# A change to a kernel

A Trainium2 kernel in raw Bass. Each change is traced through the code before it is run; then its result is given, and at the end why.

## The inputs

From the reference program:

~~~python
D_MODEL = 1024
BATCH = 1
SEQ = 256
DEPTH = 2
CTX_LEN = 256
GRID_W = 64
Q_BLOCK = 128
ROPE_THETA = 10000.0
EPS = 1e-6
F_GROUPS = 4
F_GROUP_DIM = 128
F_WIDTH = F_GROUPS * F_GROUP_DIM
MLA_HEADS = 8
MLA_Q_RANK = 256
MLA_KV_RANK = 256
MLA_NOPE_DIM = 64
MLA_ROPE_DIM = 32
MLA_QK_DIM = MLA_NOPE_DIM + MLA_ROPE_DIM
MLA_V_DIM = 64
MLA_WIDTH = MLA_HEADS * MLA_V_DIM
GQA_HEADS = 8
GQA_KV_HEADS = 2
GQA_GROUP = GQA_HEADS // GQA_KV_HEADS
GQA_HEAD_DIM = 64
GQA_WIDTH = GQA_HEADS * GQA_HEAD_DIM
GQA_KV_WIDTH = GQA_KV_HEADS * GQA_HEAD_DIM
N_BRANCHES = 3
D_FF = 4 * D_MODEL
N_MOD = 6
KV_COLS = MLA_KV_RANK + MLA_ROPE_DIM + 2 * GQA_KV_WIDTH
KV_SPLITS = (MLA_KV_RANK, MLA_KV_RANK + MLA_ROPE_DIM, MLA_KV_RANK + MLA_ROPE_DIM + GQA_KV_WIDTH)
REST_SPLITS = (F_WIDTH, F_WIDTH + MLA_Q_RANK, F_WIDTH + MLA_Q_RANK + GQA_WIDTH)
IN_COLS = KV_COLS + F_WIDTH + MLA_Q_RANK + GQA_WIDTH + N_BRANCHES * D_MODEL
DEPTH_2 = 1
CHUNK = 64
D_MIX = D_MODEL
LRU_HEADS = 4
def setup_inputs(seed=0):
    out = dict(first_inputs(seed))
    for name, value in second_inputs(seed + 1).items():
        if name != "x":
            out[name + "_2"] = value
    return out
def setup_inputs(seed=0):
    import zlib
    import numpy as np
    out = dict(_drawn_inputs(seed))
    spreads = {}
    factors = {'ctx': 2.986,
     'b_ada': 2.872,
     'b_gate': 8.0,
     'mla_q_g': 8.0,
     'mla_kv_g': 8.0,
     'w_uq': 4.127,
     'w_uk': 5.531,
     'gqa_q_g': 8.0,
     'gqa_k_g': 8.0,
     'lru_ba_2': 8.0,
     'lru_bx_2': 8.0,
     'lru_norm_g_2': 4.645,
     'fox_qnorm_g_2': 3.783,
     'fox_knorm_g_2': 6.41,
     'fox_norm_g_2': 3.734,
     'rwkv_w2_2': 8.0,
     'rwkv_a0_2': 5.802,
     'rwkv_kk_2': 8.0,
     'rwkv_ka_2': 3.376,
     'rwkv_ln_g_2': 8.0,
     'rwkv_ln_b_2': 8.0,
     'norm2_g_2': 4.392,
     'router_gb_2': 8.0,
     'router_eb_2': 8.0}
    for name, (base, spread) in spreads.items():
        noise = np.random.default_rng([zlib.crc32(name.encode()), seed]).standard_normal(out[name].shape)
        drawn = base * np.exp(spread * noise) if base else spread * noise
        out[name] = __import__('jax').numpy.asarray(drawn.astype(out[name].dtype))
    for name, factor in factors.items():
        out[name] = (out[name] * factor).astype(out[name].dtype)
    return out
~~~

## The kernel

This version passes the check below. Parts that the changes do not touch are left out, as marked.

~~~python
from contextlib import ExitStack
import numpy as np
import concourse.bass as bass
from concourse import mybir
F32 = mybir.dt.float32
F32R = mybir.dt.float32r
ALU = mybir.AluOpType
ACT = mybir.ActivationFunctionType
AX = mybir.AxisListType
EXP_LN = "natural_log_exp_and_others"
SIGMOID = "sigmoid_and_others"
P = 128
D = 1024
KT = D // P
S = 256
# ... lines 16 to 20 left out
HEADS = 8
SCALE_M = 96 ** -0.5
SCALE_G = 64 ** -0.5
# ... lines 24 to 65 left out
    before = 0
# ... lines 67 to 119 left out
        self.bank, self.turn = bank, turn
# ... lines 121 to 132 left out
def attention_items(l):
    out = []
    for branch in ("m", "g"):
        for q in range(tiles_of(l)):
            for h in range(HEADS):
                out.append((branch, q, h, 0, 512) if q < 2 else (branch, q, h, S, S))
    return out
FOX_ITEMS = [("x", q, h, 0, P * (q + 1)) for q in range(2) for h in range(HEADS)]
# ... lines 141 to 152 left out
    n, tiles = len(items), 0
# ... lines 154 to 164 left out
def plan_jobs():
    p = Plan()
    for l in range(DEPTH):
# ... lines 168 to 191 left out
        for b in range(2):
            p.add(l, "qr", b)
# ... lines 194 to 198 left out
        for b in range(2):
            p.add(l, "rot", f"qr{b}")
        plan_attention(p, (l, "att"), attention_items(l))
# ... lines 202 to 236 left out
    plan_attention(p, "fox", FOX_ITEMS)
# ... lines 238 to 245 left out
    for j in range(6):
        for x in ("T1", "X", "XT"):
            if x == "X" and j == 5:
# ... lines 249 to 280 left out
def build(nc, stream, columns, const1, const2, x, ctx_in, ln_rows, out):
    plan = plan_jobs()
    with ExitStack() as ctx:
# ... lines 284 to 303 left out
        big = sb("big", NFF * 512)
# ... lines 305 to 311 left out
        stat = sb("stat", 224)
# ... lines 313 to 331 left out
        psum = ctx.enter_context(nc.psum_tensor("psum", [P, BANKS, 512], F32))
        def c(name, rows=slice(0, P)):
            at, n = C1[name]
            return c1[rows, at:at + n]
        def cols(name, i=0, n=1):
            at = COL[name][0] + i
            return col[:, at:at + n]
# ... lines 339 to 347 left out
        qg = slots(11, 4)
        qr = slots(15, 2)
        vm = slots(17, 4)
        out_g = slots(17, 4)
        o_tok = slots(21, 2)
        probs = slots(23, 3)
        probs_t = view(work, 23 * 512, 2, 512)
# ... lines 355 to 357 left out
        qn = feat[:, 0:4]
# ... lines 359 to 367 left out
        def k2(name, rows=slice(0, P)):
            at, n = C2[name]
            return c2[rows, at:at + n]
# ... lines 371 to 379 left out
        probs2 = more(3, S)
        probs_t2 = more(2, S)
        o_tok2 = more(2, 512)
# ... lines 383 to 405 left out
        def probs_sq(s):
            return dft_mid[:, s] if s < 4 else qr[:, 0]
# ... lines 408 to 418 left out
        m8, gq8 = stat[:, 216:218], stat[:, 218:219]
# ... lines 420 to 422 left out
        tiles_started = sem("tiles_started")
        bank_full = [sem(f"bank_full{i}") for i in range(BANKS)]
        bank_free = [sem(f"bank_free{i}") for i in range(BANKS)]
# ... lines 426 to 448 left out
        neg_max = sem("neg_max")
# ... lines 450 to 468 left out
        def claim(pe, job):
            if job.turn:
                pe.wait_ge(bank_free[job.bank], job.turn)
        def first_item(tag):
            return sum(len(attention_items(l)) for l in range(tag[0]))
# ... lines 474 to 508 left out
        def _(pe):
# ... lines 510 to 535 left out
            def feature_blocks(n, names, tag, tokens, ready):
                for b, name in enumerate(names):
                    s = step_of(n) + 2 * b
                    job = plan[tag, name]
                    claim(pe, job)
# ... lines 541 to 549 left out
                                if t == 0 and k == 0:
                                    started(s, mm)
                        mm[1].then_inc(split_started, 1)
                        mm = mm[2]
                    else:
# ... lines 555 to 568 stand in the diff
                    for t in range(tiles):
                        claim(pe, plan[(*tag, half, t)])
                    for g in range(per):
                        w = tile(n + half * per + g)
                        for t in range(tiles):
# ... lines 574 to 582 left out
            def split_token_major(n, tag, tiles, kt, lhs, ready=None):
                s = step_of(n)
                for half in range(2):
                    for t in range(tiles):
                        claim(pe, plan[(*tag, half, t)])
                    for k in range(kt):
                        take(s)
                        if ready and half == 0:
                            pe.wait_ge(relu_free, ready + k)
# ... lines 592 to 600 left out
            def attention(tag, items, S_mm, v_of, probs, probs_t, o_tok):
                n = len(items)
                for i in range(n + 5):
                    if i < n:
                        job = plan[tag, "S", i]
                        claim(pe, job)
                        S_mm(items[i], psum[:, job.bank, 0:items[i][4]]).then_inc(bank_full[job.bank], 1)
                    if 2 <= i < n + 2:
                        job = plan[tag, "T", i - 2]
                        claim(pe, job)
                        if tag == "fox":
# ... lines 612 to 614 left out
                        for k in range(items[i - 2][4] // P):
                            mm = pe.transpose(psum[:, job.bank, k * P:k * P + P],
                                              probs[:, (i - 2) % 3, k * P:k * P + P], ident)
                        mm.then_inc(bank_full[job.bank], 1)
                    if 3 <= i < n + 3:
                        branch, q, h, first, keys = items[i - 3]
                        job = plan[tag, "O", (i - 3) // HEADS]
                        if h == 0:
                            claim(pe, job)
                        freed(pe, plan[tag, "T", i - 3])
                        for k in range(keys // P):
                            p = probs_t[:, (i - 3) % 2, k * P:k * P + P]
                            v = v_of(branch, first // P + k, h)
                            if tag == "fox":
# ... lines 629 to 637 left out
                    if tag != "fox" and ada_sums_at(tag[0], i) is not None:
                        chunk, streams = ada_sums_at(tag[0], i), tiles_of(tag[0]) // 2
                        job = plan[tag, "ada", chunk]
                        claim(pe, job)
# ... lines 642 to 648 left out
                    if tag == "fox" and i >= HEADS + 4 and (i - HEADS - 4) % HEADS == 0:
                        t = (i - HEADS - 4) // HEADS
                        job = plan[tag, "OT", t]
                        claim(pe, job)
                        pe.wait_ge(b2["onorm"], t + 1)
                        for b in range(4):
                            mm = pe.transpose(psum[:, job.bank, b * P:b * P + P],
                                              o_tok[:, t % 2, b * P:b * P + P], ident)
                        mm.then_inc(bank_full[job.bank], 1)
            def one(job, lhs, rhs, n, wait=None):
                claim(pe, job)
# ... lines 660 to 670 left out
            for l in range(DEPTH):
# ... lines 672 to 676 left out
                claim(pe, job)
                def ada_chunks(i, later):
                    for chunk in range(2):
                        rows = plan[l, "ada rows", chunk]
                        if later:
                            pe.wait_ge(bank_free[rows.bank], i + (rows.turn + 1))
                        else:
                            claim(pe, rows)
                        for half in range(2):
                            m = L + T_ADA + 2 * chunk + half
                            pe.wait_ge(tile_loaded[m % RING], 16 * i + 16 * (m // RING + 1 + later))
                            for k in range(4):
                                mm = pe.matmul(psum[0:2, rows.bank, :], silu_c[:, 4 * half + k],
# ... lines 690 to 693 left out
                        mm.then_inc(bank_full[rows.bank], 1)
                    for chunk in range(2):
                        rows = plan[l, "ada rows", chunk]
                        pe.wait_ge(bank_free[rows.bank], i + (rows.turn + 1 + later))
# ... lines 698 to 708 left out
                claim(pe, plan[l, "ss", "ckv"])
# ... lines 710 to 714 left out
                for s, name in enumerate(["kg"] + [f"qg{b}" for b in range(4)]):
                    pe.wait_ge(squares_ready, 7 * l + 3 + s)
                    one(plan[l, "ss", name], [bones], [probs_sq(s)[:, 0:512 if s == 0 else T]], 512 if s == 0 else T)
# ... lines 718 to 723 left out
                base = 7 * l
                pe.wait_ge(normed, base + 7)
                one(plan[l, "rot", "kr"], [c("rot32")], [kr[:, 0:S]], S)
                one(plan[l, "rot", "kg"], [c("rot64")], [kg[:, 0:S]], S)
                for b in range(4):
                    one(plan[l, "rot", f"qg{b}"], [c("rot64")], [qg[:, b, 0:S]], S)
                w = tile(L + T_UP)
                for b in range(4):
                    job = plan[l, "kn", b]
                    claim(pe, job)
# ... lines 734 to 743 left out
                for b in range(6):
                    job = plan[l, "qn", b] if b < 4 else plan[l, "qr", b - 4]
                    claim(pe, job)
# ... lines 747 to 752 left out
                for s in range(n // 2):
                    for g in range(4):
                        job = plan[l, "dft1", s, g]
                        claim(pe, job)
# ... lines 757 to 766 left out
                for b in range(2):
                    freed(pe, plan[l, "qr", b])
                    one(plan[l, "rot", f"qr{b}"], [c("rot32")], [qr[:, b, 0:S]], S)
                def S_mm(item, o):
# ... lines 771 to 773 left out
                    if branch == "m":
                        r = slice(64 * (h % 2), 64 * (h % 2) + 64)
                        pe.matmul(o, qn[r, h // 2, t], kn[r, h // 2, a], start=True, stop=False)
                        r = slice(32 * (h % 4), 32 * (h % 4) + 32)
                        return pe.matmul(o, qr[r, h // 4, t], kr[r, a], start=False, stop=True,
                                         tile_position=(32 * (h % 4), 0))
                    r = slice(64 * (h // 4), 64 * (h // 4) + 64)
                    return pe.matmul(o, qg[r, h % 4, t], kg[r, a], start=True, stop=True)
# ... lines 782 to 786 left out
                for b in range(4):
                    freed(pe, plan[l, "kn", b])
                    freed(pe, plan[l, "vm", b])
                    freed(pe, plan[l, "qn", b])
                attention((l, "att"), attention_items(l), S_mm, v_of, probs, probs_t, o_tok)
# ... lines 792 to 794 left out
                freed(pe, plan[(l, "att"), "O", 2 * n - 1])
                freed(pe, plan[(l, "att"), "O", 2 * n - 2])
                for b in range(KT):
                    w = tile(L + T_BR + b)
                    for r, src in enumerate((f_in, out_m, out_g)):
                        job = plan[l, "branch", b, r]
                        claim(pe, job)
# ... lines 802 to 829 left out
            for t in range(2):
                claim(pe, plan["b2", "v", t])
# ... lines 832 to 845 left out
            for name, w in (("r", "wa"), ("i", "wx")):
                job = plan["lru", name]
                claim(pe, job)
# ... lines 849 to 853 left out
            for name, r in (("w", slice(0, 32)), ("a", slice(32, 64)), ("g", slice(64, 128))):
                job = plan["rwkv", name]
                claim(pe, job)
# ... lines 857 to 880 left out
            attention("fox", FOX_ITEMS, S_fox, lambda branch, k, h: v2[:, k, h * 64:h * 64 + 64],
                      probs2, probs_t2, o_tok2)
# ... lines 883 to 887 left out
            for name, src in (("Btok", Bm), ("Ktok", Km), ("Vtok", pm[:, 4:6])):
                job = plan["rwkv", name]
                claim(pe, job)
# ... lines 891 to 895 left out
            for name, src in (("BR", Bm), ("KR", Km)):
                for m in range(4):
                    job = plan["rwkv", name, m]
                    claim(pe, job)
# ... lines 900 to 911 left out
            claim(pe, job)
# ... lines 913 to 917 left out
            for j in range(6):
                pe.wait_ge(b2["lev"], j + 1)
                for half in range(2):
                    job = plan["rwkv", "T1", j, half]
                    claim(pe, job)
                    if j:
                        freed(pe, plan["rwkv", "X", j - 1, half])
# ... lines 925 to 928 left out
                for what in ("X", "XT"):
                    if what == "X" and j == 5:
                        continue
                    for half in range(2):
                        freed(pe, plan["rwkv", "T1", j, half])
                        job = plan["rwkv", what, j, half]
                        claim(pe, job)
# ... lines 936 to 944 left out
            for x in range(4):
                claim(pe, plan["rwkv", "O", x])
            for cc in range(4):
                t, r = cc // 2, slice(64 * (cc % 2), 64 * (cc % 2) + 64)
                old = state[cc % 2]
                if cc:
                    pe.wait_ge(b2["ST"], cc)
                    for h in (0, 2, 1, 3):
                        job = plan["rwkv", "U", cc, h % 2]
                        if h < 2:
                            claim(pe, job)
# ... lines 956 to 963 left out
                claim(pe, job)
# ... lines 965 to 970 left out
                if cc < 3:
                    job = plan["rwkv", "ST", cc]
                    claim(pe, job)
# ... lines 974 to 1006 left out
            for t in range(2):
                freed(pe, plan["fox", "OT", t])
# ... lines 1009 to 1013 left out
            claim(pe, job)
# ... lines 1015 to 1030 left out
            def down(s, e, ready, last=False, i=0, per=0):
                pe.wait_ge(b2["hid"], ready)
# ... lines 1033 to 1048 left out
            gate_up(m0, 0, lambda job: claim(pe, job))
            job = plan["combT",]
            claim(pe, job)
# ... lines 1052 to 1057 left out
            for e in range(8):
                job = plan["comb", e]
                claim(pe, job)
# ... lines 1061 to 1065 left out
            for half in range(2):
                for t in range(2):
                    job = plan["moe", half, t]
                    claim(pe, job)
# ... lines 1070 to 1076 left out
            for e in range(12, 16):
                s = m0 + 8 + 12 * e
                if e < 15:
                    gate_up(s, e + 1, lambda job: claim(pe, job))
# ... lines 1081 to 1084 left out
        def _(dve):
            count = {"post": 0, "rms": 0, "rows": 0, "items": 0, "feat": 0}
# ... lines 1087 to 1092 left out
            def half_stats(t, half):
                dve.bn_stats(stat[:, t * 12 + half * 6:t * 12 + half * 6 + 6],
                             resid[:, t, half * 512:half * 512 + 512])
            def mean_variance(t):
                dve.drain()
                return dve.bn_aggr(stat[:, 48 + 2 * t:50 + 2 * t], stat[:, t * 12:t * 12 + 12])
# ... lines 1099 to 1102 left out
            def layer_norm_rows(tiles):
                base = count["post"]
                dve.wait_ge(rows_in, 16 * (count["rows"] + 1))
                for t in range(tiles):
                    dve.wait_ge(post_rstd, base + t + 1)
                    dve.scalar_tensor_tensor(resid[:, t], resid[:, t], stat[:, 48 + 2 * t:49 + 2 * t],
                                             lnr[:, 0], ALU.subtract, ALU.mult)
                    dve.drain()
                    ins = dve.scalar_tensor_tensor(resid[:, t], resid[:, t], stat[:, 56 + t:57 + t],
                                                   lnr[:, 1], ALU.mult, ALU.add)
                    if t == tiles - 1:
                        ins.then_inc(rows_used, 1)
                    dve.drain()
                count["post"] += tiles
                count["rows"] += 1
            def norm_tokens(tiles):
                for t in range(tiles):
                    stats(t)
                    dve.drain()
                    dve.tensor_scalar(stat[:, 204 + t:205 + t], stat[:, 48 + 2 * t:49 + 2 * t], -1.0, None,
                                      ALU.mult).then_inc(stats_ready, 1)
            def rms_tokens():
                base = count["rms"]
                for t in range(2):
                    dve.wait_ge(rstd_ready, base + t + 1)
                    dve.tensor_scalar(xn[:, t], resid[:, t], stat[:, 56 + t:57 + t], None,
# ... lines 1129 to 1143 left out
            def modulated(tag, tiles, shift, scale, low):
                def of(x, job, k):
                    for v in range(tiles // 2):
                        ins = dve.tensor_scalar(x[:, v * S:v * S + S], psum[:, job.bank, v * S:v * S + S],
                                                mod[:, scale * KT + k, v:v + 1], mod[:, shift * KT + k, v:v + 1],
                                                ALU.mult, ALU.add)
                    return ins
# ... lines 1151 to 1158 left out
            def residual(tag, half, tiles, scale=ALPHA, last=True):
                for t in range(tiles):
# ... lines 1161 to 1166 left out
                    dve.scalar_tensor_tensor(resid[:, t, hs], resid[:, t, hs], scale, exact[t % 2],
# ... lines 1168 to 1176 left out
            def ada_part(l, k):
# ... lines 1178 to 1182 left out
                for v in range(tiles_of(l) // 2):
                    a = ada_sum[chunk % 2][:, v]
                    if kk:
                        ins = dve.scalar_tensor_tensor(a, w, silu_c[:, kk, v:v + 1], a, ALU.mult, ALU.add)
                    else:
                        ins = dve.tensor_scalar(a, w, silu_c[:, kk, v:v + 1], None, ALU.mult)
                    if k % 4 == 0 and v == 0:
                        ins.then_inc(tiles_started, 1)
                if kk == KT - 1:
                    ins.then_inc(ada_partial, 1)
# ... lines 1193 to 1197 left out
                                  cols(f"b_ada{l}", at, 4).unsqueeze(2).to_broadcast([P, 4, streams]),
                                  ALU.add).then_inc(bank_free[job.bank], 1)
            def gain_diagonals(l, w):
                for v in range(tiles_of(l) // 2):
                    dve.tensor_tensor(diag[w][:, v].rearrange("p (k f) -> p k f", f=P),
# ... lines 1203 to 1218 stand in the diff
                    if 2 <= i < n + 2 and copied_by_dve(tag, i - 2):
                        job = plan[tag, "T", i - 2]
                        full(dve, job)
                        keys = items[i - 2][4]
                        dve.tensor_copy(probs_t[:, i % 2, 0:keys], psum[:, job.bank, 0:keys])\
                            .then_inc(bank_free[job.bank], 1)
                    if tag != "fox" and 1 <= i <= n:
                        freed(dve, plan[tag, "S", i - 1])
                        dve.reciprocal(stat[:, 192 + (i - 1) % 8:193 + (i - 1) % 8],
                                       stat[:, 127 + i:128 + i]).then_inc(sum_inverse, 1)
# ... lines 1229 to 1236 stand in the diff
                        dve.wait_ge(b2["fox_rstd"], t + 1)
                        dve.tensor_scalar(o_tok[:, t % 2], o_tok[:, t % 2], stat[:, 212 + t:213 + t], None,
                                          ALU.mult).then_inc(b2["onorm"], 1)
                    if tag == "fox" and i >= HEADS + 2 and (i - HEADS - 2) % HEADS == 0:
                        t = (i - HEADS - 2) // HEADS
                        job, r = plan[tag, "O", t], 192 + 8 * (t % 2)
                        freed(dve, plan[tag, "S", HEADS * t + HEADS - 1])
                        dve.reciprocal(stat[:, r:r + HEADS], stat[:, 128 + HEADS * t:128 + HEADS * t + HEADS])
                        full(dve, job)
                        dve.drain()
                        dve.tensor_tensor(o_tok[:, t % 2].rearrange("p (h v) -> p h v", v=64),
                                          psum[:, job.bank, :].rearrange("p (h v) -> p h v", v=64),
                                          stat[:, r:r + HEADS].unsqueeze(2).to_broadcast([P, HEADS, 64]),
                                          ALU.mult).then_inc(bank_free[job.bank], 1)
                count["items"] += n
# ... lines 1252 to 1254 left out
            dve.tensor_scalar(stat[:, 16:32], stat[:, 0:16], 1.0, None, ALU.add)
            dve.drain()
            dve.reciprocal(stat[:, 32:48], stat[:, 16:32])
            dve.drain()
            dve.tensor_tensor(silu_c.rearrange("p k v -> p v k"), cc16.rearrange("p (v k) -> p v k", v=2),
                              stat[:, 32:48].rearrange("p (v k) -> p v k", v=2), ALU.mult).then_inc(silu_ready, 1)
            dve.nop().then_inc(relu_free, 2)
            dve.wait_ge(x_in, 32)
            for l in range(DEPTH):
# ... lines 1264 to 1276 left out
                modulated((l, "h1"), 4, 0, 1, feat_lo)
                for name, to in (("ckv0", ckv[:, 0]), ("ckv1", ckv[:, 1]), ("kr", kr), ("kg", kg),
                                 ("cq0", cq[:, 0]), ("cq1", cq[:, 1]), ("qg0", qg[:, 0]),
                                 ("qg1", qg[:, 1]), ("qg2", qg[:, 2]), ("qg3", qg[:, 3])):
                    job, w = plan[l, name], T if "q" in name else 512
# ... lines 1282 to 1298 stand in the diff
                with dve.Fori(0, GATE_BLOCKS // BANKS - 1) as i:
                    for j in range(16):
                        low_part(s_gate + 16 + j, i, 16)
                split.next = s_gate + 2 * GATE_BLOCKS
                dve.drain()
                rope(plan[l, "rot", "kr"], kr, "cos32", "sin32", 0)
                rope(plan[l, "rot", "kg"], kg, "cos64", "sin64", 1)
                for b in range(4):
                    rope(plan[l, "rot", f"qg{b}"], qg[:, b], "cos64", "sin64", 2 + b)
# ... lines 1308 to 1313 left out
                        job = plan[l, "dft2", s, g]
                        full(dve, job)
                        dve.tensor_copy(f_in[:, g, s * S:s * S + S], psum[:, job.bank, 0:S])\
                            .then_inc(bank_free[job.bank], 1)
                dve.drain()
# ... lines 1319 to 1326 stand in the diff
                    for r in range(3):
                        job, g = plan[l, "branch", b, r], gates[:, r * KT + b, 0:T]
                        full(dve, job)
                        freed(dve, plan[l, "gate", r * KT + b])
                        dve.tensor_tensor(g, psum[:, job.bank, 0:T], g, ALU.mult)\
# ... lines 1332 to 1393 left out
            for j in (2, 1, 0):
                dve.drain()
                d = 3 - j
                for b in range(2):
                    ins = dve.scalar_tensor_tensor(lru[0][:, b, d:], f2[:, b, 0:S - d],
                                                   cols("conv_w", 4 * b + j), lru[0][:, b, d:],
                                                   ALU.mult, ALU.add)
            ins.then_inc(b2["xc"], 1)
# ... lines 1402 to 1405 left out
            for b in range(7):
                ins = dve.scalar_tensor_tensor(pm[:, b], pm[:, b], cols("mu", b), pc[:, b], ALU.mult, ALU.add)
            ins.then_inc(b2["mixed"], 1)
# ... lines 1409 to 1415 left out
            dve.tensor_scalar(gq8, cols("fox_q_g"), SCALE_G, None, ALU.mult)
# ... lines 1417 to 1430 left out
            dve.tensor_scalar(m8, stat[:, 220:222], -8.0, None, ALU.mult)
            dve.drain()
            freed(dve, plan["lru", "r"])
            for b in range(2):
                ins = dve.tensor_scalar(lru[1][:, b], lru[1][:, b], m8[:, b:b + 1], None, ALU.mult)
            ins.then_inc(b2["log_a"], 1)
# ... lines 1437 to 1456 left out
            for s in range(8):
                a = f2[:, 4 + s]
                dve.wait_ge(b2["rsq"], s + 1)
                dve.scalar_tensor_tensor(a, a, gq8 if s < 4 else cols("fox_k_g"), sq2(s), ALU.mult,
# ... lines 1461 to 1483 left out
            dve.tensor_tensor(Bm, rw["kk"], rw["a"], ALU.mult)
            dve.tensor_tensor(A, rw["kk"], rw["ld"], ALU.mult)
            dve.tensor_tensor(Km, Km, rw["Wi"], ALU.mult)
            dve.drain()
            dve.tensor_tensor(Bm, Bm, rw["Wi"], ALU.mult)
# ... lines 1489 to 1495 stand in the diff
                .then_inc(bank_free[job.bank], 1)
            dve.wait_ge(b2["y_rstd"], 1)
            for b in range(2):
                dve.scalar_tensor_tensor(y_t[:, b], lru[1][:, b], cols("lru_norm_g", b), lru[0][:, 0],
                                         ALU.mult, ALU.mult)
            for name, to in (("Btok", Btok), ("Ktok", Ktok), ("Vtok", Vtok)):
                job = plan["rwkv", name]
                full(dve, job)
                dve.tensor_copy(flat(to), psum[:, job.bank, :]).then_inc(bank_free[job.bank], 1)
            for name, to in (("BR", BR), ("KR", KR)):
                for m in range(4):
# ... lines 1507 to 1509 left out
                    dve.tensor_tensor(to[:, at:at + 3:2], psum[:, job.bank, :].rearrange("p (a b) -> p a b", b=S),
# ... lines 1511 to 1515 left out
            for j in range(6):
                for what, to in (("X", inv_x), ("XT", inv_xt)):
                    if what == "X" and j == 5:
                        continue
                    for half in range(2):
                        job, v = plan["rwkv", what, j, half], flat(to[:, 4 * half:4 * half + 4])
# ... lines 1522 to 1613 left out
            def first_max(v, top):
                eq, best, hot = new(2, 4), new(2), new(2, 4)
                dve.reduce_max(top, v, AX.X)
# ... lines 1617 to 1621 left out
                dve.reduce_max(best, eq, AX.X)
# ... lines 1623 to 1638 left out
            dve.tensor_reduce(el, prod.rearrange("p t (g e) -> p t e g", e=4), AX.X, ALU.add)
# ... lines 1640 to 1649 left out
            dve.tensor_reduce(g_sum, g_exp, AX.X, ALU.add)
# ... lines 1651 to 1664 left out
            for t in range(2):
                ins = dve.tensor_tensor(comb16[:, t].rearrange("p (g e) -> p g e", e=4), sel16[t],
                                        hot1[:, t].unsqueeze(1).to_broadcast([P, 4, 4]), ALU.mult)
            ins.then_inc(b2["comb"], 1)
# ... lines 1669 to 1701 left out
        def _(act):
            count = {"post": 0, "stats": 0, "items": 0, "feat": 0}
            def high_part(s, i=0, per=0):
# ... lines 1705 to 1708 left out
                act.activation(w_hi[:, s % SPLIT_BUFFERS], ring(m % RING)[:, q * 512:q * 512 + 512], ACT.Copy)\
# ... lines 1710 to 1713 left out
            act.activation(stat[:, 0:16], col[:, COL["c"][0]:COL["c"][0] + 16], ACT.Exp, bias=cols("zero"),
                           scale=-1.0).then_inc(silu_exp, 1)
            def rstd(to, of, eps, scale=1.0):
                act.activation(to, of, ACT.Ln, bias=eps, scale=scale)
                act.drain()
                return act.activation(to, to, ACT.Exp, bias=cols("zero"), scale=-0.5)
            def token_rstd(tiles, ready, done, which):
                for t in range(tiles):
                    act.wait_ge(ready, count[which] + t + 1)
                    rstd(stat[:, 56 + t:57 + t], stat[:, 49 + 2 * t:50 + 2 * t], cols("eps")).then_inc(done, 1)
                count[which] += tiles
            def normed_tokens(tiles):
                for t in range(tiles):
                    act.wait_ge(stats_ready, count["stats"] + t + 1)
                    rstd(stat[:, 56 + t:57 + t], stat[:, 49 + 2 * t:50 + 2 * t], cols("eps"))
                    act.drain()
                    act.activation(stat[:, 200 + t:201 + t], stat[:, 204 + t:205 + t], ACT.Copy,
                                   scale=stat[:, 56 + t:57 + t])
                    act.drain()
                    act.activation(xn[:, t], resid[:, t], ACT.Identity, bias=stat[:, 200 + t:201 + t],
                                   scale=stat[:, 56 + t:57 + t]).then_inc(xn_ready, 1)
                count["stats"] += tiles
            def high_features(width):
                for k in range(KT):
                    act.wait_ge(feat_exact, count["feat"] + k + 1)
# ... lines 1739 to 1755 stand in the diff
                        act.wait_ge(sum_inverse, first_item(tag) + i)
                        act.activation(probs[:, p, 0:keys], probs[:, p, 0:keys], ACT.Copy,
                                       scale=stat[:, 192 + (i - 1) % 8:193 + (i - 1) % 8]).then_inc(probs_ready, 1)
                    if 2 <= i < n + 2 and not copied_by_dve(tag, i - 2):
                        job = plan[tag, "T", i - 2]
                        evacuate(job, probs_t[:, i % 2, 0:items[i - 2][4]], items[i - 2][4])
                    if tag == "fox" and i >= HEADS + 2 and (i - HEADS - 2) % HEADS == 0:
                        t = (i - HEADS - 2) // HEADS
                        freed(act, plan[tag, "O", t])
                        act.activation(f2[:, 0:2], o_tok[:, t % 2].rearrange("p (a b) -> p a b", b=S), ACT.Square,
                                       accum_out=stat[:, 212 + t:213 + t])
                        act.drain()
                        rstd(stat[:, 212 + t:213 + t], stat[:, 212 + t:213 + t], cols("eps"), 1.0 / 512)\
                            .then_inc(b2["fox_rstd"], 1)
                    late = 4 if tag == "fox" else 2
                    if i >= HEADS + late and (i - HEADS - late) % HEADS == 0:
                        t = (i - HEADS - late) // HEADS
                        job = plan[tag, "OT" if tag == "fox" else "O", t]
                        full(act, job)
                        to(t, items[HEADS * t], job)
                count["items"] += n
            next_rows = 0
            for l in range(DEPTH):
# ... lines 1779 to 1781 left out
                def ada(i=0, first=0):
                    for chunk in range(2):
                        rows = plan[l, "ada rows", chunk]
                        act.wait_ge(bank_full[rows.bank], i + (rows.turn + 1 + first))
                        act.activation(ada_rows[0:2, chunk], psum[0:2, rows.bank, :], ACT.Copy)\
                            .then_inc(bank_free[rows.bank], 1)
# ... lines 1788 to 1794 left out
                def squares(name, to, of, signal=True):
                    ahead(name)
                    freed(act, plan[l, name])
                    ins = act.activation(to, of, ACT.Square)
                    if signal:
                        ins.then_inc(squares_ready, 1)
# ... lines 1801 to 1803 left out
                evacuate(plan[l, "vg"], vg.rearrange("p a b -> p (a b)"), 512)
                for g in range(4):
                    ahead(f"f{g}")
                    evacuate(plan[l, f"f{g}"], f_in[:, g, 0:T], T)
                squares("cq0", tmp[:, 2, 0:T], cq[:, 0, 0:T], False)
                squares("cq1", tmp[:, 3, 0:T], cq[:, 1, 0:T])
                squares("kg", probs_sq(0), kg)
                for b in range(4):
                    squares(f"qg{b}", probs_sq(1 + b)[:, 0:T], qg[:, b, 0:T])
                for name, rows, w, k in ([("ckv", tmp[:, 0], 512, 256), ("cq", tmp[:, 2], T, 256),
                                          ("kg", probs_sq(0), 512, 64)]
                                         + [(f"qg{b}", probs_sq(1 + b), T, 64) for b in range(4)]):
# ... lines 1816 to 1818 left out
                    act.activation(rows[:, 0:w], psum[:, job.bank, 0:w], ACT.Ln, bias=cols("eps"),
                                   scale=1.0 / k).then_inc(bank_free[job.bank], 1)
                    act.drain()
                    act.activation(rows[:, 0:w], rows[:, 0:w], ACT.Exp, bias=cols("zero"), scale=-0.5)\
# ... lines 1823 to 1826 left out
                def gate(b, i=0):
                    job = plan[l, "gate", b]
                    act.wait_ge(bank_full[job.bank], i + (job.turn + 1))
                    act.activation(big[:, bass.ds(4096 * i + 512 * b, T)], psum[:, job.bank, 0:T], ACT.Sigmoid,
                                   bias=col[:, bass.ds(8 * i + (at + b), 1)]).then_inc(bank_free[job.bank], 1)
# ... lines 1832 to 1840 left out
                if l:
                    act.wait_ge(rows_used, next_rows)
                act.dma_start(rows_t[:, :], ln_rows[next_rows].partition_broadcast(P)).then_inc(rows_in, 16)
                next_rows += 1
                act.preload_act_table_set(EXP_LN)
# ... lines 1846 to 1854 stand in the diff
                def to_features(t, item, job):
                    to = out_m if item[0] == "m" else out_g
                    q = item[1]
# ... lines 1858 to 1865 stand in the diff
                if l == DEPTH - 1:
                    act.dma_start(c2, const2).then_inc(const2_in, 16)
                split.until(s_up + AHEAD, s_up)
                token_rstd(n, post_stats, post_rstd, "post")
                for v in range(n // 2):
                    for half in range(2):
                        evacuate(plan[l, "g", 5, v, half], gain_rows[:, v, half * 512:half * 512 + 512], 512)
# ... lines 1873 to 1895 left out
            def rms(wait, scratch):
                act.wait_ge(resid_ready, wait)
                for t in range(2):
                    act.drain()
                    act.activation(scratch, resid[:, t], ACT.Square, accum_out=stat[:, 60 + t:61 + t])
                    act.drain()
                    rstd(stat[:, 56 + t:57 + t], stat[:, 60 + t:61 + t], cols("eps"), 1.0 / D)\
# ... lines 1903 to 1907 left out
            for b in range(1, 20, 2):
                split.until(s_in + 2 * b + 2 + AHEAD, s_in)
                evacuate(plan["b2", IN2_NAMES[b]], f2[:, b], S)
# ... lines 1911 to 1919 left out
            act.activation(stat[:, 220:222], cols("lru_lambda", 0, 2), ACT.Exp, bias=cols("zero"), scale=-1.0)
            act.activation(probs2[H, 0], f2[H, 19], ACT.Abs, bias=cols("fox_fb")[H])
            act.drain()
            act.activation(stat[:, 220:222], stat[:, 220:222], ACT.Ln, bias=cols("one")).then_inc(b2["spl"], 1)
            act.activation(probs2[H, 1], probs2[H, 0], ACT.Exp, bias=cols("zero")[H], scale=-1.0)
# ... lines 1925 to 1927 left out
            act.activation(f2[H, 19], probs2[H, 1], ACT.Ln, bias=cols("one")[H]).then_inc(b2["log_f"], 1)
# ... lines 1929 to 1932 left out
            def blocks(job, to, func, bias):
                full(act, job)
                for b in range(2):
                    ins = act.activation(to[:, b], psum[:, job.bank, b * S:b * S + S], func, bias=cols(bias, b))
                ins.then_inc(bank_free[job.bank], 1)
# ... lines 1938 to 1941 left out
            evacuate(plan["rwkv", "g"], rw2("g"), 512)
            act.activation(rw["Wi"], rw["Wi"], ACT.Tanh, scale=float(np.sqrt(2 / np.pi))).then_inc(b2["gelu"], 1)
            act.wait_ge(b2["log_a"], 1)
            u = f2[:, 0:2]
            act.activation(u, lru[1], ACT.Tanh, scale=-1.0).then_inc(b2["tanh_a"], 1)
            act.preload_act_table_set(EXP_LN)
            for s in range(8):
                job = plan["ss", ("q%d" % s) if s < 4 else "k%d" % (s - 4)]
                full(act, job)
                act.activation(sq2(s), psum[:, job.bank, 0:S], ACT.Ln, bias=cols("eps"), scale=1.0 / 64)\
                    .then_inc(bank_free[job.bank], 1)
                act.drain()
                act.activation(sq2(s), sq2(s), ACT.Exp, bias=cols("zero"), scale=-0.5).then_inc(b2["rsq"], 1)
            act.wait_ge(b2["sqrt_b"], 1)
            act.wait_ge(b2["lru_b"], 1)
            act.activation(lru[0], u, ACT.Ln, bias=cols("zero"), scale=2.0)
            act.activation(u, u, ACT.Ln, bias=cols("one")).then_inc(b2["lnd"], 1)
            act.wait_ge(b2["sqrt_b"], 2)
            act.drain()
            act.activation(lru[0], lru[0], ACT.Exp, bias=cols("zero"), scale=0.5)
            act.activation(u, lru[1], ACT.Exp, bias=cols("zero")).then_inc(b2["exp_a"], 1)
            freed(act, plan["rwkv", "kk"])
            act.activation(rw["t"], rw["t"], ACT.Ln, bias=cols("zero"))
            act.drain()
            act.activation(rw["t"], rw["t"], ACT.Exp, bias=cols("zero"), scale=-0.5).then_inc(b2["kk_rstd"], 1)
            act.wait_ge(b2["cl"], 1)
            act.activation(rw["W"], rw["cl"], ACT.Exp, bias=cols("zero")).then_inc(b2["expW"], 1)
            act.activation(rw["Wi"], rw["cl"], ACT.Exp, bias=cols("zero"), scale=-1.0).then_inc(b2["expW"], 1)
            act.activation(rw["ld"], rw["ld"], ACT.Exp, bias=cols("zero")).then_inc(b2["expW"], 1)
            def fox_features(t, item, job):
                for b in range(4):
# ... lines 1973 to 1979 stand in the diff
                .then_inc(bank_free[job.bank], 1)
            act.drain()
            act.activation(lru[0][:, 0], lru[0][:, 0], ACT.Exp, bias=cols("zero"), scale=-0.5)\
                .then_inc(b2["y_rstd"], 1)
            for j in range(6):
                for half in range(2):
                    evacuate(plan["rwkv", "T1", j, half], flat(inv_t1[:, 4 * half:4 * half + 4]), 512)
            job = plan["rwkv", "var"]
            full(act, job)
            act.activation(rw2("ld"), psum[:, job.bank, :], ACT.Ln, bias=cols("gn_eps"), scale=1.0 / 64)\
                .then_inc(bank_free[job.bank], 1)
            act.drain()
            act.activation(rw2("ld"), rw2("ld"), ACT.Exp, bias=cols("zero"), scale=-0.5).then_inc(b2["o_rstd"], 1)
# ... lines 1993 to 1998 left out
            act.activation(r(58, 8), r(50, 8), ACT.Exp, bias=cols("zero")).then_inc(b2["route_exp"], 1)
            split.until(m0 + 8, m0)
            act.wait_ge(b2["route2_shift"], 1)
            act.activation(r(76, 2), r(74, 2), ACT.Exp, bias=cols("zero")).then_inc(b2["route2_exp"], 1)
            for e in range(8):
                evacuate(plan["comb", e], flat(comb_b[:, 2 * e:2 * e + 2]), 512)
            act.preload_act_table_set(SIGMOID)
            def expert(e, steps, weight, i=0, per=0, experts=0, jobs=0):
# ... lines 2007 to 2012 left out
                act.activation(hid_hi[:, p], hid[:, p], ACT.Copy).then_inc(b2["hid_high"], 1)
            moe_experts(act, split, high_part, expert, lambda at: None)
            full(act, plan["moe", 1, 1])
            for t in range(2):
                act.activation(out_sb[:, t, 512:1024], psum[:, plan["moe", 1, t].bank, :], ACT.Copy)\
# ... lines 2018 to 2060 left out
def pack_stream(i):
    r = np.arange
    tiles = []
    for l in range(DEPTH):
# ... lines 2065 to 2068 left out
        qg = [np.concatenate([q0 + r(b * 64, b * 64 + 64), q0 + r((b + 4) * 64, (b + 4) * 64 + 64)])
              for b in range(4)]
        tiles.append(pairs(blocks_of(w, [r(0, 128), r(128, 256), np.tile(r(256, 288), 4), r(288, 416),
                                         r(416, 544)] + [544 + r(b * P, b * P + P) for b in range(4)]
                                     + [1056 + r(b * P, b * P + P) for b in range(2)] + qg)))
# ... lines 2074 to 2104 left out
def pack_columns(i):
# ... lines 2106 to 2112 left out
    for l in range(DEPTH):
# ... lines 2114 to 2117 left out
        put(f"gqa_q_g{l}", np.tile(i["gqa_q_g"][l], 2))
# ... lines 2119 to 2134 left out
def rope_tables(d):
# ... lines 2136 to 2138 left out
    rows, cols = (t // 64).astype(np.float32), (t % 64).astype(np.float32)
    ang = np.concatenate([rows[:, None] * freqs, cols[:, None] * freqs], 1).astype(np.float32).T
# ... lines 2141 to 2165 left out
def constants_2(i):
# ... lines 2167 to 2180 left out
    bias = np.tile(np.concatenate([i["router_gb_2"][0], i["router_eb_2"][0]]), (P, 1))
    parts = [causal, np.concatenate([same & (s < t), same & (s <= t)], 1), *levels, reset, lora,
             diagonal(i["lru_wa_2"]), diagonal(i["lru_wx_2"]), rows_first(route), bias,
# ... lines 2184 to 2187 left out
def kernel(**inputs):
    import concourse.bacc as bacc
    from concourse.bass_utils import run_bass_kernel_spmd as run
    i = {k: np.asarray(v) for k, v in inputs.items()}
# ... lines 2192 to 2198 left out
    aps = [nc.dram_tensor(name, a.shape, F32, kind="ExternalInput").ap() for name, a in arrays.items()]
# ... lines 2200 to 2203 left out
~~~

## The check

Each version is built for the chip and then run in the instruction-level simulator with its race detector on. The run must end, and the outputs must be finite and agree with the reference within bounds. A version can fail by a data race, a semaphore race, a deadlock, NaN or inf, wrong values, a read of memory that it has not written, or a refusal by the build. The simulator fills memory that was never written with NaN and refuses most reads of bytes that still belong to an earlier tile.

## Change 1, to the kernel above

~~~diff
--- before.py
+++ after.py
@@ -555,14 +555,16 @@
                         mm = block_products(s, psum[:, job.bank, 0:T], T, feat_lo, tag=None if b else ready)
                     mm.then_inc(bank_full[job.bank], 1)
             def transposes(tag, tiles, ready, base):
-                pe.wait_ge(ready, base)
                 for k in range(KT):
-                    job = plan[(*tag, k)]
-                    claim(pe, job)
-                    for t in range(tiles):
+                    claim(pe, plan[(*tag, k)])
+                for t in range(tiles):
+                    pe.wait_ge(ready, base - tiles + t + 1)
+                    for k in range(KT):
+                        job = plan[(*tag, k)]
                         mm = pe.transpose(psum[:, job.bank, t * P:t * P + P],
                                           xn[:, t, k * P:k * P + P], ident)
-                    mm.then_inc(bank_full[job.bank], 1)
+                        if t == tiles - 1:
+                            mm.then_inc(bank_full[job.bank], 1)
             def token_major(n, tag, tiles, kt, lhs):
                 per = kt // 4
                 for half in range(2):
@@ -1203,16 +1205,14 @@
                                       ident.unsqueeze(1).to_broadcast([P, KT, P]),
                                       mod[:, w * KT:(w + 1) * KT, v:v + 1].to_broadcast([P, KT, P]),
                                       ALU.mult).then_inc(gain_diag, 1)
-            def attention(tag, items, scale, probs_t, o_tok):
+            def attention(tag, items, probs_t, o_tok):
                 n, base = len(items), count["items"]
                 for i in range(n + 5):
                     if i < n:
                         job, m = plan[tag, "S", i], 64 + i
                         full(dve, job)
-                        dve.reduce_max(stat[:, 208 + i % 2:209 + i % 2], psum[:, job.bank, 0:items[i][4]], AX.X)
-                        dve.drain()
-                        dve.tensor_scalar(stat[:, m:m + 1], stat[:, 208 + i % 2:209 + i % 2],
-                                          -scale(items[i]), None, ALU.mult).then_inc(neg_max, 1)
+                        dve.reduce_max(stat[:, m:m + 1], psum[:, job.bank, 0:items[i][4]], AX.X, negate=True)\
+                            .then_inc(neg_max, 1)
                     if tag != "fox" and ada_sums_at(tag[0], i - 1) is not None:
                         chunk = ada_sums_at(tag[0], i - 1)
                         ada_columns(tag[0], chunk, plan[tag, "ada", chunk])
@@ -1229,8 +1229,7 @@
                     if tag != "fox" and i < n:
                         a, z = ada_parts(tag[0])[i]
                         for k in range(a, z):
-                            if k > a:
-                                dve.drain()
+                            dve.drain()
                             ada_part(tag[0], k)
                     if tag == "fox" and i >= HEADS + 3 and (i - HEADS - 3) % HEADS == 0:
                         t = (i - HEADS - 3) // HEADS
@@ -1282,17 +1281,18 @@
                     split.until(s_in + 2 * IN_NAMES.index(name) + 2 + AHEAD, s_in)
                     full(dve, job)
                     dve.tensor_copy(to[:, 0:w], psum[:, job.bank, 0:w]).then_inc(bank_free[job.bank], 1)
+                dve.tensor_scalar(gq8, cols(f"gqa_q_g{l}"), SCALE_G, None, ALU.mult)
                 dve.drain()
                 r = 7 * l
                 for s, (rows, group) in enumerate([
                         (tmp[:, 0], [(ckv[:, i], f"mla_kv_g{l}", i, 512) for i in range(2)]),
                         (tmp[:, 2], [(cq[:, i], f"mla_q_g{l}", i, T) for i in range(2)]),
                         (probs_sq(0), [(kg, f"gqa_k_g{l}", 0, 512)])]
-                        + [(probs_sq(1 + b), [(qg[:, b], f"gqa_q_g{l}", 0, T)]) for b in range(4)]):
+                        + [(probs_sq(1 + b), [(qg[:, b], None, 0, T)]) for b in range(4)]):
                     split.until(s_gate + 1 + 2 * s, s_in)
                     dve.wait_ge(rstd_rows_ready, r + s + 1)
                     for a, gain, i, w in group:
-                        ins = dve.scalar_tensor_tensor(a[:, 0:w], a[:, 0:w], cols(gain, i), rows[:, 0:w],
+                        ins = dve.scalar_tensor_tensor(a[:, 0:w], a[:, 0:w], cols(gain, i) if gain else gq8, rows[:, 0:w],
                                                        ALU.mult, ALU.mult)
                     ins.then_inc(normed, 1)
                 split.until(s_gate + 16, s_in)
@@ -1319,8 +1319,7 @@
                 for b in range(2):
                     freed(dve, plan[l, "qr", b])
                     rope(plan[l, "rot", f"qr{b}"], qr[:, b], "cos32", "sin32", b)
-                attention((l, "att"), attention_items(l), lambda it: SCALE_M if it[0] == "m" else SCALE_G,
-                          probs_t, o_tok)
+                attention((l, "att"), attention_items(l), probs_t, o_tok)
                 dve.drain()
                 one_plus(4)
                 for b in range(KT):
@@ -1489,7 +1488,7 @@
             dve.tensor_tensor(R, pm[:, 0:2], rw["W"], ALU.mult).then_inc(b2["BK"], 1)
             for m in (inv_x, inv_xt):
                 dve.tensor_copy(m, ident.unsqueeze(1).to_broadcast([P, 8, P])).then_inc(b2["inv0"], 1)
-            attention("fox", FOX_ITEMS, lambda it: 1.0, probs_t2, o_tok2)
+            attention("fox", FOX_ITEMS, probs_t2, o_tok2)
             job = plan["rwkv", "bonus"]
             full(dve, job)
             dve.tensor_tensor(flat(pm[:, 2:4]), psum[:, job.bank, :], flat(pm[:, 4:6]), ALU.mult)\
@@ -1739,17 +1738,17 @@
                     act.activation(feat_hi[:, k, 0:width], exact[k % 2][:, 0:width], ACT.Copy)\
                         .then_inc(feat_high, 1)
                 count["feat"] += KT
-            def evacuate(job, to, n):
+            def evacuate(job, to, n, scale=1.0):
                 full(act, job)
-                act.activation(to, psum[:, job.bank, 0:n], ACT.Copy).then_inc(bank_free[job.bank], 1)
-            def attention(tag, items, scale, probs, probs_t, o_tok, to):
+                act.activation(to, psum[:, job.bank, 0:n], ACT.Copy, scale=scale).then_inc(bank_free[job.bank], 1)
+            def attention(tag, items, probs, probs_t, o_tok, to):
                 n, base = len(items), count["items"]
                 for i in range(n + 5):
                     if i < n:
                         job, keys = plan[tag, "S", i], items[i][4]
                         act.wait_ge(neg_max, base + i + 1)
                         act.activation(probs[:, i % 3, 0:keys], psum[:, job.bank, 0:keys], ACT.Exp,
-                                       bias=stat[:, 64 + i:65 + i], scale=scale(items[i]),
+                                       bias=stat[:, 64 + i:65 + i],
                                        accum_out=stat[:, 128 + i:129 + i]).then_inc(bank_free[job.bank], 1)
                     if tag != "fox" and 1 <= i <= n:
                         keys, p = items[i - 1][4], (i - 1) % 3
@@ -1846,9 +1845,9 @@
                 for b in range(4):
                     evacuate(plan[l, "kn", b], kn[:, b], 512)
                 for b in range(4):
-                    evacuate(plan[l, "qn", b], qn[:, b, 0:T], T)
+                    evacuate(plan[l, "qn", b], qn[:, b, 0:T], T, SCALE_M)
                 for b in range(2):
-                    evacuate(plan[l, "qr", b], qr[:, b, 0:T], T)
+                    evacuate(plan[l, "qr", b], qr[:, b, 0:T], T, SCALE_M)
                 for s in range(n // 2):
                     for g in range(4):
                         evacuate(plan[l, "dft1", s, g], dft_mid[:, g], 512)
@@ -1858,8 +1857,7 @@
                     act.activation(to[:, 0:4, q * P:q * P + P],
                                    psum[:, job.bank, :].rearrange("p (b t) -> p b t", t=P), ACT.Copy)\
                         .then_inc(bank_free[job.bank], 1)
-                attention((l, "att"), attention_items(l), lambda it: SCALE_M if it[0] == "m" else SCALE_G,
-                          probs, probs_t, o_tok, to_features)
+                attention((l, "att"), attention_items(l), probs, probs_t, o_tok, to_features)
                 for v in range(n // 2):
                     for half in range(2):
                         evacuate(plan[l, "g", 2, v, half], gain_rows[:, v, half * 512:half * 512 + 512], 512)
@@ -1973,7 +1971,7 @@
                     ins = act.activation(y_t[:, 2 + b, t * P:t * P + P], psum[:, job.bank, b * P:b * P + P],
                                          ACT.Copy, scale=cols("fox_norm_g", b))
                 ins.then_inc(bank_free[job.bank], 1)
-            attention("fox", FOX_ITEMS, lambda it: 1.0, probs2, probs_t2, o_tok2, fox_features)
+            attention("fox", FOX_ITEMS, probs2, probs_t2, o_tok2, fox_features)
             job = plan["lru", "ss"]
             full(act, job)
             act.activation(lru[0][:, 0], psum[:, job.bank, 0:S], ACT.Ln, bias=cols("eps"), scale=1.0 / S)\
~~~

### Trace

1. The diff, hunk by hunk.
 - PE `transposes`: claims all KT=8 jobs first, then loops tiles outside and k inside, waiting per tile; `bank_full` is raised on the last tile.
 - DVE `attention`: `reduce_max(..., negate=True)` writes `stat[:, 64+i]` directly. The scratch at `stat[:, 208..209]`, one drain and one `tensor_scalar` go.
 - DVE ada parts: the drain becomes unconditional.
 - DVE: `gq8` (`stat[:, 218:219]`) gets the GQA gain times SCALE_G; four qg products use it.
 - Call sites of both `attention` functions lose the scale argument.
 - ACT `evacuate` gains `scale`; qn and qr are evacuated with SCALE_M.
 - ACT Exp loses its `scale`.

2. Transposes, per-tile wait. With tiles=4 and base=4 the waits are 1, 2, 3, 4; the last equals the old wait. The printed producer `normed_tokens` raises `xn_ready` once per tile, on the activation that writes `xn[:, t]`, so value base-tiles+t+1 means tile t is written. With base=8 in a later call the waits are 5 to 8. Does `rms_tokens` also raise once per t? Its loop is `for t in range(2)`, but the line with the increment is left out, as are the calls of `transposes`. The visible start of the instruction handles one tile per trip, which suits a per-tile increment.

3. Transposes, signal. For k=0 the writes land at columns 0, 128, 256, 384 over the four tile trips, and `if t == tiles - 1` puts one increment on the last. The Trainium skill's TensorE page states that matmuls start and complete in program order, so the earlier columns have landed. One increment per job remains, so turn counts hold. Could the bank-clearing of a later transpose hurt earlier columns? The PSUM page says `first_mm` clears bits, not data, and nothing accumulates here. That is safe.

4. Transposes, claims. All eight jobs must have distinct banks, or the second claim on one bank would wait for an evacuation whose `bank_full` comes only at the end. PSUM has 8 banks; `4096 * i + 512 * b` with `GATE_BLOCKS // BANKS` agrees with BANKS=8. Whether the planner rotates strictly is left out (`Plan.add` is not printed). Eight consecutive jobs over eight rotated banks would be distinct. Does claiming before the `ready` wait create a cycle? A claim waits on evacuations of jobs PE has already issued. Those would have to depend on this call's transposes, which would mean that DVE or ACT evacuate an older job after a feature of this call. The printed orders show no such inversion: DVE runs `modulated((l, "h1"), ...)` in k order, before the `ckv0` evacuations. No cycle is visible.

5. Negated maximum. The old bias was -scale·max(S), with Exp of scale·S + bias. The new one is -max(S'), with S' = scale·S. `negate=True` gives the negated result of the reduction, which is the bias needed, provided S' really carries the scale (steps 8 and 9). The range for n=64 items is columns 64 to 127; accumulator sums occupy 128 to 191, so nothing overlaps. For fox n=16 gives 64 to 79, scale 1.0 both times.

6. Ordering of that write. `.then_inc(neg_max, 1)` sits on the reduction, and ACT has `act.wait_ge(neg_max, base + i + 1)`, still one per item. ACT reads the bank only after the DVE read finished, so there is no ACT/DVE bank collision. `bank_free` of S comes from ACT after both reads.

7. The removed drain. Which same-engine hazards did it cover? The vector page says a following instruction may read stale data without a wait. Candidates inside the loop:
 - `ada_part` reads and rewrites `a`: k of item i uses the value left by item i-1. Formerly the drain after `reduce_max` separated them; now the unconditional `dve.drain()` stands before every `ada_part`. Closed.
 - The reciprocal's input is ACT's, behind `freed(dve, plan[tag, "S", i - 1])`; its output goes to ACT through `sum_inverse`.
 - Fox: reciprocal, then `dve.drain()`, then the multiply; that drain remains. The later scaling of `o_tok` waits on `fox_rstd`, which ACT raises after `freed(act, plan[tag, "O", t])`, so the DVE multiply has completed.
 - `probs_t` copies pass through PE by `bank_free` and the next `bank_full`.
 - `ada_columns` writes mod; the layer's attention is followed by `dve.drain()` before `one_plus(4)`.
 - After fox, `inv_x` and `pm` have the retained fox drains between writer and reader.

8. `gq8`. The write is followed by the existing `dve.drain()`, then the pointer-scalar read. Is `[P, 1]` legal there? `cols(...)` had the same shape. `cols(None)` is never evaluated, because of `if gain else gq8`. Column 218 lies past the fox columns 212 and 213 and `m8` at 216 to 217, and before 220. The later `dve.tensor_scalar(gq8, cols("fox_q_g"), ...)` rewrites it before the fox q products at `gq8 if s < 4`; the printed `dve.drain()` after the `m8` write separates those, unaffected by the diff. Layer 1 rewriting it follows layer 0's reads on the same engine by a whole layer containing drains.
 Rope applies a rotation matmul and multiplications by cos and sin, all linear, so qg ends scaled by SCALE_G, and kg keeps its own gain. The "g" matmul then yields scaled S.

9. MLA. `qn` carries SCALE_M from evacuation; `qr` carries it too before `rot`, and rope is linear. The two accumulated matmuls give SCALE_M·(qn·kn + qr·kr). Is either scaled twice? The only scaling sites printed are these evacuations, and Exp has none. ACT Copy with a scale is already used (`scale=cols("fox_norm_g", b)`). Both constants are defined at the top.

10. Signatures. All four call sites (DVE and ACT, layer and fox) match the new parameter lists; PE's `attention` keeps its `S_mm, v_of, probs, probs_t, o_tok`. `evacuate`'s default 1.0 leaves other callers alone.

11. Weighing. The scale algebra, the drains and the semaphore counts close on printed lines. The riskiest new access is the early read of `xn[:, t]` in `transposes`, closed by the per-tile `.then_inc(xn_ready, 1)` and `pe.wait_ge(ready, base - tiles + t + 1)`. What remains is the eight simultaneous claims, which need distinct banks, and the unseen `rms_tokens` increment. No printed line gives a fault, so the forecast is a pass.

Verdict before the run: it passes the check (chance of passing: 82 in 100).

### Result

The version passed the check.

## Why change 1 passed

A near version failed with a data race:

~~~text
RaceCondition: Single-core race (core 0)
READ(big) without proper synchronization with prior op WRITE(big) which is DVE instruction #183, but this READ is only synchronized with DVE instructions through #182.
Prior Instruction I-9424 : DVE TensorScalarPtr wait:S[tile_loaded2]>=128 out=[dt.float32@big_set+14336:[[16384, 128], [1, 512]]] in=[dt.float32@ring_set+4096:[[8192, 128], [1, 512]], dt.float32@silu_c_set:[[16, 128], [1, 1]]] op0=AluOpType.mult reverse0=False op1=AluOpType.bypass reverse1=False apply_transpose=False is_tensor_scalar_addr=False is_scalar_tensor_tensor=False is_tensor_tensor_scan=False negate_second_output=False  update:S[tiles_started]++1
[cut]
~~~

From that version to this one:

~~~diff
--- before.py
+++ after.py
@@ -1230,6 +1230,5 @@
                         a, z = ada_parts(tag[0])[i]
                         for k in range(a, z):
-                            if k > a:
-                                dve.drain()
+                            dve.drain()
                             ada_part(tag[0], k)
                     if tag == "fox" and i >= HEADS + 3 and (i - HEADS - 3) % HEADS == 0:
~~~

The place most easily broken is the running sum in `ada_part`. For `kk` nonzero, `dve.scalar_tensor_tensor(a, w, silu_c[:, kk, v:v + 1], a, ALU.mult, ALU.add)` reads the `a` that the previous part wrote, often in an earlier item. In the kernel before the change, the `dve.drain()` between `reduce_max` and the scaling `tensor_scalar` stood in each trip ahead of that trip's first part, so `if k > a:` needed to drain only between parts of one item. The change removes that drain; the now unconditional `dve.drain()` before `ada_part(tag[0], k)` replaces it.

The near version keeps `if k > a:`. Its message names as prior write I-9424, a TensorScalarPtr multiply from `ring_set` and `silu_c_set` into `big_set`, with `tiles_started` raised: the `else` branch of `ada_part`. That is DVE instruction #183, and the read is ordered only through #182. The reader is cut off; likely it is the next part's `scalar_tensor_tensor`, the first of a later item. The rule comes from the message, and the Trainium skill's VectorE page agrees: program order does not make a same-engine read after write safe without a wait.

The scale itself is carried once by `qn`, `qr` and `gq8`, and rope and the score products are linear. The simulator pass settles nothing about the chip.

The trace in hindsight. The forecast was right. Step 7 decided it: it listed what the removed drain covered, put the `ada_part` sum first, and named the unconditional `dve.drain()` that closes it. The near version's race falls on that write. 

Steps 2 and 4 rested partly on left-out lines: the `xn_ready` increment in `rms_tokens` and the call sites of `transposes`, and the bank order given by the planner. The pass settles in the simulator that the per-tile waits are met, that eight claims held at once do not deadlock, and that the fox read of `gq8` is ordered.

To carry over. When a fused instruction removes a drain from a loop, list every later same-engine read or write that the drain also ordered, including running sums carried from one trip to the next, and find the drain or wait that now precedes each.
